# A change to a kernel

A Trainium2 kernel in raw Bass. Each change is traced through the code before it is run; then its result is given, and at the end why.

## The inputs

From the reference program:

~~~python
D_MODEL = 1024
BATCH = 1
SEQ = 512
DEPTH = 2
N_MIXERS = 2
N_SSD_LAYERS = (DEPTH + N_MIXERS - 1) // N_MIXERS
N_LRU_LAYERS = DEPTH // N_MIXERS
SSD_EXPAND = 2
SSD_D_INNER = SSD_EXPAND * D_MODEL
SSD_HEADDIM = 64
SSD_HEADS = SSD_D_INNER // SSD_HEADDIM
SSD_GROUPS = 4
SSD_HPG = SSD_HEADS // SSD_GROUPS
SSD_D_STATE = 128
SSD_CONV = 4
SSD_CHUNK = 128
SSD_CONV_DIM = SSD_D_INNER + 2 * SSD_GROUPS * SSD_D_STATE
SSD_IN_DIM = SSD_D_INNER + SSD_CONV_DIM + SSD_HEADS
LRU_WIDTH = 1280
LRU_HEADS = 10
LRU_BLOCK = LRU_WIDTH // LRU_HEADS
LRU_CONV = 4
LRU_C = 8.0
D_FF = 4 * D_MODEL
FFN_CONV = 3
EPS = 1e-6
N_EVEN = (DEPTH + 1) // 2
N_ODD = DEPTH // 2
HGRN_DIM = D_MODEL // 2
HGRN_HEAD_DIM = 128
HGRN_HEADS = HGRN_DIM // HGRN_HEAD_DIM
HGRN_CHUNK = 64
S5_DIM = D_MODEL - HGRN_DIM
S5_GROUP = 16
S5_GROUPS = S5_DIM // S5_GROUP
S5_STATE = 64
S5_DT_MIN = 1e-3
S5_DT_MAX = 1e-1
EVEN_IN = 4 * HGRN_DIM + S5_DIM
MLA_HEADS = 8
MLA_Q_RANK = 384
MLA_KV_RANK = 256
def setup_inputs(seed=0):
    out = dict(first_inputs(seed))
    for name, value in second_inputs(seed + 1).items():
        if name != "x":
            out[name + "_2"] = value
    return out
def setup_inputs(seed=0):
    import zlib
    import numpy as np
    out = dict(_drawn_inputs(seed))
    spreads = {}
    factors = {'ssd_conv_b': 3.292,
     'lru_b_gx': 8.0,
     'lru_b_ga': 8.0,
     'lru_b_out': 3.267,
     'ffn_conv_b': 3.815,
     'norm_mix_g_2': 6.161,
     'norm_ffn_g_2': 5.36,
     'final_norm_g_2': 8.309,
     'hgrn_lb_logits_2': 3.295,
     'hgrn_norm_g_2': 8.0,
     's5_a_re_2': 64.0,
     's5_a_im_2': 64.0,
     's5_log_dt_2': 64.0,
     's5_b_re_2': 64.0,
     's5_b_im_2': 64.0,
     's5_c_re_2': 64.0,
     's5_c_im_2': 64.0,
     's5_b_glu_2': 46.584,
     'mla_q_norm_g_2': 8.0,
     'mla_kv_norm_g_2': 8.0,
     'ffn_conv_b_2': 7.817}
    for name, (base, spread) in spreads.items():
        noise = np.random.default_rng([zlib.crc32(name.encode()), seed]).standard_normal(out[name].shape)
        drawn = base * np.exp(spread * noise) if base else spread * noise
        out[name] = __import__('jax').numpy.asarray(drawn.astype(out[name].dtype))
    for name, factor in factors.items():
        out[name] = (out[name] * factor).astype(out[name].dtype)
    return out
~~~

## The kernel

This version passes the check below. Parts that the changes do not touch are left out, as marked.

~~~python
import math
from contextlib import ExitStack
import numpy as np
import concourse.bass as bass
from concourse import mybir
from concourse.alu_op_type import AluOpType as ALU
ACT = mybir.ActivationFunctionType
F32 = mybir.dt.float32
F32R = mybir.dt.float32r
I32 = mybir.dt.int32
AX = mybir.AxisListType
P = 128
T = 512
D = 1024
KD = D // P
NC = T // P
# ... lines 17 to 22 left out
NL = LRU_W // P
# ... lines 24 to 30 left out
RING = 5
# ... lines 32 to 34 left out
NEG = -3.0e38
# ... lines 36 to 47 left out
NCOL = _n
NGAIN = COL["final_g"]
LRU_ORDER = [("lru_a", 5, 1024), ("lru_g0", 1, 512), ("lru_b", 2, 1024), ("lru_g1", 1, 512), ("lru_c", 2, 1024),
# ... lines 51 to 57 stand in the diff
    *LRU_ORDER, ("lru_out", 16, 640),
# ... lines 59 to 65 stand in the diff
for _name, _k, _w in SEGMENTS:
    UNIT0[_name] = _n
    WIDTH += [_w] * _k
    _n += _k
UNITS = _n
TILES = [
    ("ssd_dt", 1, 1, 1), ("ssd_xbc", 24, 1, 1), ("ssd_z", 16, 1, 1), ("ssd_out", 8, 2, 1),
    ("f0_up0", 32, 1, 1), ("f0_dn0", 8, 2, 1), ("f0_up1", 32, 1, 1), ("f0_dn1", 8, 2, 1),
    *((_n, 4, 1, 4) if _n[4] == "g" else (_n, _k, 1, 1) for _n, _k, _ in LRU_ORDER), ("lru_out", 8, 2, 1),
# ... lines 75 to 86 stand in the diff
    PART0[_name] = _n
    for _t in range(_k):
        _banks = BANKS.get(_name, range(4))
# ... lines 90 to 98 left out
def wait(eng, sem, value):
    if not isinstance(value, int) or value > 0:
        eng.wait_ge(sem, value)
class Chain:
    def __init__(self, eng, sem, n=0):
        self.eng, self.sem, self.n = eng, sem, n
    def __call__(self, ins):
        ins.then_inc(self.sem, 1)
        self.n += 1
        return self.n
    def sync(self):
        self.eng.wait_ge(self.sem, self.n)
    def link(self, ins):
        self(ins)
        self.sync()
        return self.n
def build_program(nc, dram, out_dram):
    ctx = ExitStack()
    with ctx:
        KB = 1024
# ... lines 119 to 128 stand in the diff
        BIG, M_, H_ = place["big"], place["m"], place["h"]
        def at(name, offset, shape, dt=F32):
            return nc.alloc_sbuf_tensor_at(name, list(shape), dt, offset=offset)
        cols = at("cols", place["cols"], [P, NCOL])
        ident = at("ident", place["ident"], [P, P])
        ones = at("ones", place["ones"], [P, P])
        mask_r = at("mask_r", place["mask_r"], [P, P], F32R)
# ... lines 136 to 142 stand in the diff
        h_hi = at("h_hi", H_, [P, KD, T], F32R)
        h_lo = at("h_lo", H_ + 16 * KB, [P, KD, T], F32R)
        mT = at("mT", M_, [P, KD, T])
        raw = at("raw", place["raw"], [P, RING, 1024])
        whi = at("whi", place["whi"], [P, RING, 1024], F32R)
        wlo = at("wlo", place["raw"], [P, RING, 1024], F32R)
        SCR = BIG + 76 * KB
        sqb = at("sqb", SCR, [P, 2, T])
        ntmp = at("ntmp", SCR + 4 * KB, [P, 2, T])
        rms = at("rms", SCR + 8 * KB, [P, T])
        inv = at("inv", SCR + 10 * KB, [P, T])
        nacc = at("nacc", place["nacc"], [P, T])
# ... lines 155 to 159 left out
        zr = at("zr", place["zr"], [P, T])
# ... lines 161 to 192 left out
        lam8 = at("lam8", place["lam8"], [P, 4, NL])
# ... lines 194 to 212 left out
        mm = at("mm", BIG + 16 * KB, [P, 2, 2, 2, 4, S5L])
# ... lines 214 to 225 left out
        s5k = at("s5k", BIG + 58 * KB, [P, 2, 2, 4])
        od = at("od", BIG, [P, 7, T])
        cq_hi = at("cq_hi", BIG + 14 * KB, [P, 3, T], F32R)
# ... lines 229 to 242 stand in the diff
        stat = at("stat", SCR + 8 * KB, [P, 4, 32])
        bank = [ctx.enter_context(nc.psum_tensor(f"bank{b}", [P, T], F32)) for b in range(8)]
        def sem(name):
            return ctx.enter_context(nc.semaphore(name))
        w_in = [sem(f"w_in{s}") for s in range(RING)]
        hi_done = sem("hi_done")
        split_done = sem("split_done")
        done = sem("done")
        bank_free = [sem(f"bank_free{b}") for b in range(8)]
        c_in, c_rest = sem("c_in"), sem("c_rest")
        x_in = [sem(f"x_in{k}") for k in range(0, KD, 2)]
        consts = sem("consts")
        out_sem = sem("out_sem")
        n_sq, n_mm, n_rms, n_inv, n_t, n_hi, n_lo = (sem("n_" + s) for s in ("sq", "mm", "rms", "inv", "t", "hi", "lo"))
        s_sq, s_acc, s_mm, s_rms, s_inv = (sem("s_" + s) for s in ("sq", "acc", "mm", "rms", "inv"))
        p_hi, p_lo, b_t, x_new = (sem("p_" + s) for s in ("high", "low", "t", "x"))
        def w(eng, s, v):
            wait(eng, s, v)
        def split_hi(u):
# ... lines 262 to 268 left out
            act.activation(whi[:, s, 0:WIDTH[u]], raw[:, s, 0:WIDTH[u]], ACT.Copy).then_inc(hi_done, 1)
        class Stage:
# ... lines 271 to 273 left out
            def bank(self, t):
                return bank[PLACE[self.name, t][0]]
            def free(self, t):
                return bank_free[PLACE[self.name, t][0]]
            def split_ahead(self, k):
                split_hi(self.u0 + k + RING)
            def unit_ready(self, eng, k):
                w(eng, done, UNIT_END[self.u0 + k])
            def tile_ready(self, eng, t):
                w(eng, done, self.part0 + (t + 1) * self.q)
# ... lines 284 to 286 left out
            def freed(self, eng, t):
                b, n = PLACE[self.name, t]
                w(eng, bank_free[b], n + 1)
            def all_freed(self, eng, banks):
                for b in banks:
                    w(eng, bank_free[b], USED[self.name][b])
            def pe_tile(self, pe, t, rhs, ready=None):
# ... lines 294 to 297 left out
                for q, blocks in enumerate(self.ks):
# ... lines 299 to 301 left out
                    for b in range(blocks):
                        if ready is not None:
                            ready(kt)
                        hi, lo = rhs(kt)
# ... lines 306 to 311 left out
        def pe_first(pe, tiles, rhs, ready):
# ... lines 313 to 316 left out
            for kt in range(n):
                ready(kt)
                hi, lo = rhs(kt)
                for st, t in tiles:
# ... lines 321 to 323 left out
                    wh, wl = whi[:, s, b * P:b * P + P], wlo[:, s, b * P:b * P + P]
                    out = st.bank(t)[:]
                    pe.matmul(out, wh, hi, start=kt == 0, stop=False)
                    pe.matmul(out, wh, lo, start=False, stop=False)
                    last = pe.matmul(out, wl, hi, start=False, stop=kt == n - 1)
                    if kt == n - 1:
                        last.then_inc(done, st.q)
# ... lines 331 to 337 stand in the diff
        def col(name, k=0, n=1):
            c = COL[name] + k
            if isinstance(c, int):
                return cols[:, c:c + n]
            return cols[:, bass.ds(c, n)]
        class Norm:
            count = dict(sq=0, mm=0, rms=0, t=0, hi=0)
# ... lines 345 to 356 left out
            def act(self, act, ready):
                for k in range(self.K):
                    ready(act, k)
                    w(act, n_mm, self.m0 + k - 1)
                    act.activation(sqb[:, (self.sq0 + k) % 2, :], self.squared(k), ACT.Square).then_inc(n_sq, 1)
                w(act, n_mm, self.m0 + self.K)
                w(act, n_inv, self.r0)
                act.activation(rms[:], bank[7][:], ACT.Sqrt, bias=eps[:], scale=1.0 / self.n).then_inc(n_rms, 1)
                if self.mode == "split":
                    for k in range(self.K):
                        w(act, n_t, self.t0 + k + 1)
                        act.activation(self.hi(k), ntmp[:, (self.t0 + k) % 2, :], ACT.Copy).then_inc(n_hi, 1)
            def pe(self, pe):
                for k in range(self.K):
                    w(pe, n_sq, self.sq0 + k + 1)
                    pe.matmul(bank[7][:], ones[:], sqb[:, (self.sq0 + k) % 2, :], start=k == 0,
                              stop=k == self.K - 1).then_inc(n_mm, 1)
            def dve(self, dve):
                w(dve, n_rms, self.r0 + 1)
                w(dve, n_t, self.t0)
                dve.reciprocal(inv[:], rms[:]).then_inc(n_inv, 1)
                w(dve, n_inv, self.r0 + 1)
                def low(k):
                    w(dve, n_hi, self.h0 + k + 1)
                    dve.tensor_tensor(self.lo(k), ntmp[:, (self.t0 + k) % 2, :], self.hi(k).bitcast(F32),
                                      ALU.subtract).then_inc(n_lo, 1)
                for k in range(self.K):
                    b = (self.t0 + k) % 2
                    if self.mode == "split" and k >= 2:
                        w(dve, n_lo, self.h0 + k - 1)
                    if self.mode == "split" and k < 2:
                        w(dve, n_lo, self.h0)
                    dst = self.src(k) if self.mode == "final" else ntmp[:, b, :]
                    dve.scalar_tensor_tensor(out=dst, in0=self.src(k), scalar=self.gain(k), in1=inv[:],
                                             op0=ALU.mult, op1=ALU.mult).then_inc(n_t, 1)
                    if self.mode == "split" and k >= 1:
                        low(k - 1)
                if self.mode == "split":
                    low(self.K - 1)
            def lo_ready(self, pe, k):
                w(pe, n_lo, self.h0 + k + 1)
# ... lines 398 to 407 left out
        class Stat:
            count = 0
# ... lines 410 to 412 left out
            def square(self, act, k, src):
# ... lines 414 to 419 left out
                act.activation(sqb[:, k % 2, :], src, ACT.Square).then_inc(s_sq, 1)
# ... lines 421 to 434 left out
            def pe(self, pe):
                pe.wait_ge(s_acc, 6 * self.i + 6)
                w(pe, s_rms, self.i)
                pe.matmul(bank[7][:], ones[:], nacc[:], start=True, stop=False)
                pe.wait_ge(s_sq, 8 * self.i + 8)
                pe.matmul(bank[7][:], ones[:], sqb[:, 1, :], start=False, stop=True).then_inc(s_mm, 1)
            def inverse_ready(self, eng):
                eng.wait_ge(s_inv, self.i + 1)
        class Post:
            count = 0
# ... lines 445 to 459 left out
        class Pre:
            count = 0
# ... lines 462 to 473 left out
            def lo_ready(self, pe, k):
                pe.wait_ge(p_lo, self.h0 + k + 1)
            def act(self, act, last):
                def keep(k):
                    self.lo_ready(act, k)
                    act.activation(xT[:, k, :], self.x(k), ACT.Copy)
                    self.stat.square(act, k, self.x(k))
                for k in range(KD):
                    self.post.x_ready(act, k)
                    self.act_high(act, k)
                    if k:
                        keep(k - 1)
                    if k == 4:
                        last.split_ahead(KD * last.q - 1)
                keep(KD - 1)
                self.stat.root(act, ipre[:])
            def dve(self, dve):
                for k in range(KD):
                    self.dve_low(dve, k)
# ... lines 493 to 511 left out
        class FFN:
            count = 0, 0
# ... lines 514 to 525 left out
            def pe(self, pe):
                for a in range(2):
                    up, dn = self.up[a], self.dn[a]
                    if a == 0:
                        self.norm.pe_first(pe, [(up, t) for t in range(3)])
                    for t in range(3 if a == 0 else 0, 2 * self.pairs[a]):
                        up.pe_tile(pe, t, rhs_h)
                    for t in range(KD):
                        dn.pe_tile(pe, t, lambda kt: (act_hi[:, kt, :], act_lo[:, kt, :]),
                                   (lambda kt: up.freed(pe, 2 * kt + 1)) if t == 0 else None)
            def act(self, act, down=None):
                func = ACT.Gelu_apprx_tanh if self.kind == "gelu" else ACT.Silu
                for a in range(2):
                    up, dn, prev = self.up[a], self.dn[a], self.prev[a]
                    for j in range(self.pairs[a]):
# ... lines 541 to 544 left out
                        act.activation(bg[:], tg[:, e, :], ACT.Identity, bias=self.prm_col(j + prev, 3),
                                       scale=self.prm_col(j + prev, 2)).then_inc(self.tap, 1)
# ... lines 547 to 549 left out
                        if self.taps == 2:
                            act.wait_ge(self.u, i * 2 + 2)
                            act.activation(bv[:], tv[:, e, :], ACT.Identity, bias=self.prm_col(j + prev, 7),
                                           scale=self.prm_col(j + prev, 6)).then_inc(self.tap, 1)
# ... lines 554 to 561 left out
            def dve(self, dve, after=None):
                for a in range(2):
                    up, dn, prev = self.up[a], self.dn[a], self.prev[a]
                    def low(j):
                        dve.wait_ge(self.hi, self.p0 + j + prev + 1)
                        dve.tensor_tensor(act_lo[:, j, :], up.bank(2 * j + 1)[:], act_hi[:, j, :].bitcast(F32),
                                          ALU.subtract).then_inc(up.free(2 * j + 1), 1)
                    def conv(dst, src, j, v):
# ... lines 570 to 574 left out
                        dve.wait_ge(self.c1, n + 1)
# ... lines 576 to 600 left out
                    for t in range(KD):
                        dn.tile_ready(dve, t)
                        dst = (xT if onto_x else mT)[:, t, :]
                        if onto_x or a == 1:
                            dve.tensor_tensor(dst, dn.bank(t)[:], dst, ALU.add).then_inc(dn.free(t), 1)
                        else:
                            dve.tensor_copy(dst, dn.bank(t)[:]).then_inc(dn.free(t), 1)
# ... lines 608 to 637 left out
        def residual_pre_dve(dve, st, pre):
            for t in range(KD):
                st.tile_ready(dve, t)
                dve.tensor_tensor(xT[:, t, :], xT[:, t, :], st.bank(t)[:], ALU.add).then_inc(st.free(t), 1)
            pre.dve(dve)
        s_u, s_tap, s_c1 = sem("conv_u"), sem("conv_tap"), sem("conv_c")
        dt_act, dt_dve = sem("dt_act"), sem("dt_dve")
        act_own, dve_own = sem("act_own"), sem("dve_own")
        tr_dt = sem("tr_dt")
        tr_x, xdt_ok, z_scaled, z_tanh, z_gate = (sem(s) for s in ("tr_x", "xdt_ok", "z_scaled", "z_tanh", "z_gate"))
        g_cb, g_bt, g_cbm, g_bn, g_xdd, g_ds, g_ent = (
            sem("g_" + s) for s in ("cb", "bt", "cbm", "bn", "xdd", "ds", "ent"))
        p_sel, p_cs, p_E, p_S, p_c2, p_ec, p_off, p_om, p_xd, p_y, p_ev, p_g = (
            sem("p_" + s) for s in ("sel", "cs", "E", "S", "c2", "ec", "off", "om", "xd", "y", "ev", "g"))
        gn_sq, gn_mm, gn_ln, gn_inv, gn_n, gn_hi, gn_lo, gn_acc = n_sq, n_mm, n_rms, n_inv, n_t, n_hi, n_lo, sem("n_acc")
        Norm.count = dict(sq=NX, mm=SSD_G, rms=SSD_G, t=NX, hi=NX)
        l_u, l_x, l_sg, l_tap, l_hi, l_lo = (sem("l_" + s) for s in ("scaled", "x", "sg", "tap", "hi", "lo"))
        l_lam, l_a, l_sq, l_q, l_s, l_y, l_h, l_ph, l_pl = (
            sem("l_" + s) for s in ("lam", "a", "a2", "q", "s", "y", "h", "prod_hi", "prod_lo"))
        norm0 = pre("mix_pre", 0)
        post0 = post("mix_post", 0)
        def chunk(t3, c):
            return t3[:, c * P:(c + 1) * P]
# ... lines 661 to 667 stand in the diff
                for n, src in enumerate((csT, dtT, dd[:, 1, :])):
                    for c in range(NC):
                        last = pe.transpose(bank[4][:, (n * NC + c) * 32:(n * NC + c) * 32 + 32],
                                            src[0:32, c * P:(c + 1) * P], ident[0:32, 0:32])
                last.then_inc(tr_dt, 1)
                pe.wait_ge(dt_dve, 4)
                pe.matmul(bank[5][:, 0:P], ones[0:32, :], diag[:].rearrange("p a b -> p (a b)"), start=True,
# ... lines 675 to 685 left out
            def z_blocks(n):
                for _, b in zip(range(n), z_next):
# ... lines 688 to 692 left out
                    hi, lo = rhs_h(kt)
# ... lines 694 to 816 left out
        def lam_dve(dve, own):
            lam = col("lru_lam", 0, NL)
            v0, u, v, ln = (lam8[:, n, :] for n in range(4))
            bias = col("lru_bgx", 0, 2 * NL)
# ... lines 821 to 832 left out
        def ssd_act(act, own):
# ... lines 834 to 874 left out
            for t in range(24):
                dt_step(t)
                act.wait_ge(s_u, t + 1)
                act.activation(st.bank(t)[:], ctap[:, t % 2, :], ACT.Identity, bias=col("ssd_conv", t * 5 + 4),
                               scale=col("ssd_conv", t * 5 + 3)).then_inc(s_tap, 1)
# ... lines 880 to 1104 left out
        def lru_pe(pe):
            def tiles(first, end):
# ... lines 1107 to 1134 left out
        def lru_act(act, own):
# ... lines 1136 to 1153 left out
            def decay(k):
                l_gate[k // 2].freed(act, 2 * (k % 2) + 1)
                own.link(act.activation(lth[:, k, :], ga[:, k, :], ACT.Tanh, bias=lam8[:, 1, k:k + 1],
                                        scale=lam8[:, 1, k:k + 1]))
                act.activation(ga[:, k, :], ga[:, k, :], ACT.Exp, bias=lam8[:, 0, k:k + 1],
                               scale=lam8[:, 0, k:k + 1]).then_inc(l_a, 1)
# ... lines 1160 to 1346 left out
        def even_pe(pe):
# ... lines 1348 to 1418 left out
            def s5_out(m, r, n_even):
                t0 = (m - 1) * S5L
# ... lines 1421 to 1517 left out
        def even_dve(dve, own):
# ... lines 1519 to 1533 left out
            def scale(t):
                st.tile_ready(dve, t)
                b = st.bank(t)[:]
                if t // 4 in (1, 4):
                    dve.tensor_tensor(b, b, ipre[:], ALU.mult).then_inc(e_u, 1)
                else:
                    dve.tensor_tensor(ev[:, t, :], b, ipre[:], ALU.mult).then_inc(st.free(t), 1)
# ... lines 1541 to 1707 left out
        def s5_angles(dve, own):
# ... lines 1709 to 1715 left out
            dve.engine_nop().then_inc(v_prm, 1)
        def s5_coefficients(dve, own):
# ... lines 1718 to 1738 left out
            dve.engine_nop().then_inc(v_prm, 1)
        def s5_pool(pool):
# ... lines 1741 to 1753 left out
            cos, sin = tab[:, 0], tab[:, 1]
            first = [t[:, :, 0] for t in (cos, sin)]
            t0, t1_ = ptmp[:, 0], ptmp[:, 1]
# ... lines 1757 to 1776 left out
            pool.tensor_tensor(bbara[:, 0], bbara[:, 0], t0, ALU.subtract).then_inc(v_bb, 1)
            pool.tensor_tensor(bbara[:, 1], bbara[:, 1], t1_, ALU.add).then_inc(v_bb, 1)
            pool.wait_ge(v_bb, 2)
            t0, t1_ = ptmp2[:, 0], ptmp2[:, 1]
            products((cca[:, 0], cc[:, 0], wide(8)), (t0, cc[:, 1], wide(9)), (cca[:, 1], cc[:, 1], wide(8)),
                     (t1_, cc[:, 0], wide(9)))
# ... lines 1783 to 1795 stand in the diff
        x_out = sem("x_out")
        SCALE = 192.0 ** -0.5
        NA = MLA_H * NC
        def small_stage_pe(pe, st, tiles, per_unit, kts, operands, ready):
            for t in range(tiles):
                st.pe_start(pe, t)
                u, j = t // per_unit, t % per_unit
                s = (st.u0 + u) % RING
                if j == 0:
                    pe.wait_ge(split_done, st.u0 + u + 1)
                for kt in range(kts):
                    if t == 0:
                        ready(kt)
                    (ah, al), (bh, bl) = operands(s, j, kt, t)
                    out = st.bank(t)[:]
                    pe.matmul(out, ah, bh, start=kt == 0, stop=False)
# ... lines 1812 to 1825 stand in the diff
            st = stage["od_in"]
# ... lines 1827 to 1856 stand in the diff
                for c in range(n % NC + 1):
                    last = pe.transpose(chunk(bank[6 + n % 2], c), chunk(prb[:, n % 2, :], c), ident[:])
                last.then_inc(a_t, 1)
# ... lines 1860 to 1878 left out
            st = stage["od_out"]
            pe.wait_ge(a_ol, MLA_H)
            for t in range(8):
                st.pe_tile(pe, t, rhs_h)
        def mla_act(act, own):
            st = stage["od_in"]
# ... lines 1885 to 1900 stand in the diff
            for n in range(NA + 2):
# ... lines 1902 to 1913 stand in the diff
                    high((n - 2) // NC)
            residual_pre_act(act, stage["od_out"], ffn_pre3)
        def mla_dve(dve, own):
            st = stage["od_in"]
            dve.wait_ge(a_pos, 16)
            own.link(dve.tensor_copy(ang[:, 0, :], pos_i[:]))
            own.link(dve.tensor_scalar(ang[:, 0, :], ang[:, 0, :], col("freq"), None, ALU.mult))
            reduced(dve, own, trig[:, 0, :], ang[:, 1, :], ang[:, 0, :], False)
            reduced(dve, own, trig[:, 1, :], ang[:, 1, :], ang[:, 0, :], True)
            dve.engine_nop().then_inc(a_ang, 1)
            norm3.stat.inverse_ready(dve)
# ... lines 1925 to 1967 stand in the diff
                dve.wait_ge(a_oh, h + 1)
                dve.tensor_tensor(h_lo[:, h, :], bank[h % 2][:], h_hi[:, h, :].bitcast(F32), ALU.subtract).then_inc(a_ol, 1)
            row_max(0)
            for n in range(NA + 2):
                if n + 1 < NA:
                    row_max(n + 1)
                if n < NA:
                    L = (n % NC + 1) * P
# ... lines 1976 to 2003 left out
                sp.dma_start(out_dram[:, k, :], xT[:, k, :]).then_inc(out_sem, 16)
            sp.wait_ge(out_sem, 16 * KD)
        @block_ctx.gpsimd
# ... lines 2007 to 2032 stand in the diff
                    s, n = u % RING, WIDTH[u]
                    pool.wait_ge(hi_done, u + 1)
                    pool.tensor_tensor(wlo[:, s, 0:n], raw[:, s, 0:n], whi[:, s, 0:n].bitcast(F32), ALU.subtract)\
# ... lines 2036 to 2065 left out
            def square_sum(j):
                pool.wait_ge(gn_sq, j + 1)
                pool.tensor_tensor(nacc[:], nacc[:], sqg[:], ALU.add).then_inc(gn_acc, 1)
# ... lines 2069 to 2168 left out
        def _(act):
# ... lines 2170 to 2173 left out
            for k in range(KD):
                if k < RING:
                    split_hi(k)
# ... lines 2177 to 2183 stand in the diff
            act.activation(sel3[:, 0:32], pre_sel[:], ACT.Copy)
            act.activation(sel3[:, 32:64], pre_sel[:], ACT.Copy, scale=-1.0)
            norm0.stat.root(act, ipre[:])
            ssd_act(act, own)
            ffn_pre0.act(act, stage["ssd_out"])
# ... lines 2189 to 2210 left out
        def _(dve):
            own = Chain(dve, dve_own)
            norm0.dve(dve)
            dve.wait_ge(consts, 12)
# ... lines 2215 to 2246 left out
def _layout(a):
# ... lines 2248 to 2261 left out
        for h, (lo, hi) in enumerate(((0, 12), (12, 22))):
# ... lines 2263 to 2276 left out
    r1, r2 = oin[:, 640:672], oin[:, 672:704]
    seg["od_in"] = _pack(np.concatenate([oin[:, 0:640]] + [r1] * 4 + [r2] * 4, axis=1), (8,))
    uq = a["mla_w_uq_2"][0].reshape(384, 8, 192)
# ... lines 2280 to 2283 left out
    uv = ukv[:, :, 128:256].reshape(2, P, 2, 512).transpose(2, 1, 0, 3)
# ... lines 2285 to 2309 left out
    c2 = np.stack([a["s5_c_re_2"][0], a["s5_c_im_2"][0]]).transpose(0, 1, 3, 2)
# ... lines 2311 to 2330 left out
~~~

## The check

Each version is built for the chip and then run in the instruction-level simulator with its race detector on. The run must end, and the outputs must be finite and agree with the reference within bounds. A version can fail by a data race, a semaphore race, a deadlock, NaN or inf, wrong values, a read of memory that it has not written, or a refusal by the build. The simulator fills memory that was never written with NaN and refuses most reads of bytes that still belong to an earlier tile. The race detector takes semaphore waits and drains, with what follows from them, as order. Queue order serves between TensorE's matmuls and transposes, except in the row-tile case below; on another engine it does not order a compute instruction's write after an earlier compute instruction's read, whatever the distance. It also counts as data races, when nothing orders them, two engines on one PSUM bank and 32-partition quadrant, reads included; two matmuls from different row tiles of one tiling mode into one bank and quadrant; and two Pool instructions in which different Q7 cores both read or both write the same 16 partitions, the cores being counted from each operand's start partition. A wait on an engine's compute instruction covers its earlier compute instructions. Most reads of SBUF or PSUM bytes last written under another tensor's name are refused, padding included.

## Change 1, to the kernel above

~~~diff
--- before.py
+++ after.py
@@ -51,7 +51,8 @@
              ("lru_g2", 1, 512), ("lru_d", 1, 1024), ("lru_g3", 1, 512), ("lru_e", 2, 1024), ("lru_g4", 1, 512),
              ("lru_f", 8, 1024)]
 SOURCE = {"lru_a": ("lru_in", 10), "lru_b": ("lru_in", 15), "lru_c": ("lru_in", 17), "lru_d": ("lru_in", 19),
-          "lru_e": ("lru_in", 0), "lru_f": ("lru_in", 2), **{f"lru_g{g}": ("lru_gate", g) for g in range(5)}}
+          "lru_e": ("lru_in", 0), "lru_f": ("lru_in", 2), **{f"lru_g{g}": ("lru_gate", g) for g in range(5)},
+          "uqr": ("uq", 4), "uqn": ("uq", 0)}
 SEGMENTS = [
     ("ssd_dt", 1, 1024), ("ssd_xbc", 24, 1024), ("ssd_z", 16, 1024), ("ssd_out", 16, 1024),
     ("f0_up0", 32, 1024), ("f0_dn0", 16, 1024), ("f0_up1", 32, 1024), ("f0_dn1", 16, 1024),
@@ -59,7 +60,7 @@
     ("f1_up0", 32, 1024), ("f1_dn0", 16, 1024), ("f1_up1", 32, 1024), ("f1_dn1", 16, 1024),
     ("ev_in", 20, 1024), ("glu", 2, 1024), ("ev_out", 8, 1024),
     ("f2_up0", 24, 1024), ("f2_dn0", 16, 768), ("f2_up1", 20, 1024), ("f2_dn1", 16, 640),
-    ("od_in", 7, 1024), ("uq", 6, 768), ("uk", 2, 1024), ("uv", 2, 1024), ("od_out", 8, 1024),
+    ("od_in", 7, 1024), ("uqr", 2, 768), ("uqn", 4, 768), ("uk", 2, 1024), ("uv", 2, 1024), ("od_out", 8, 1024),
     ("f3_up0", 24, 1024), ("f3_dn0", 16, 768), ("f3_up1", 20, 1024), ("f3_dn1", 16, 640),
 ]
 UNIT0, WIDTH, _n = {}, [], 0
@@ -75,12 +76,13 @@
     ("f1_up0", 32, 1, 1), ("f1_dn0", 8, 2, 1), ("f1_up1", 32, 1, 1), ("f1_dn1", 8, 2, 1),
     ("ev_in", 20, 1, 1), ("glu", 4, 1, 2), ("ev_out", 8, 1, 1),
     ("f2_up0", 24, 1, 1), ("f2_dn0", 8, 2, 1), ("f2_up1", 20, 1, 1), ("f2_dn1", 8, 2, 1),
-    ("od_in", 7, 1, 1), ("uq", 12, 1, 2), ("uk", 8, 1, 4), ("uv", 8, 1, 4), ("od_out", 8, 1, 1),
+    ("od_in", 7, 1, 1), ("uqr", 4, 1, 2), ("uqn", 8, 1, 2), ("uk", 8, 1, 4), ("uv", 8, 1, 4), ("od_out", 8, 1, 1),
     ("f3_up0", 24, 1, 1), ("f3_dn0", 8, 2, 1), ("f3_up1", 20, 1, 1), ("f3_dn1", 8, 2, 1),
 ]
 WIDE = {"ev_in", "od_in", *(f"f{f}_up{a}" for f in range(4) for a in range(2))}
 PART0, UNIT_END, PLACE, USED = {}, [], {}, {}
 BANKS = {"ssd_dt": (3,), "ssd_z": (0, 1), "ssd_out": (4, 5, 0, 1), **{_name: range(6) for _name in WIDE}, **{f"lru_g{_g}": (4, 5, 6, 7) for _g in range(5)},
+         "uqn": (4, 5, 0, 2, 1, 3),
          "lru_b": (1, 2), "lru_c": (3, 0), "lru_d": (1,), "lru_e": (2, 3)}
 _n, _used = 0, [0] * 8
 for _name, _k, _q, _p in TILES:
@@ -119,10 +121,10 @@
         base = 16512
         place = {}
         for name, size in (("cols", NCOL * 4 + (-NCOL * 4) % 32), ("ident", 512), ("ones", 512), ("mask_r", 512),
-                           ("neg_diag", 512), ("pair_mask", 512), ("eps", 32), ("x", 16 * KB), ("h", 32 * KB),
+                           ("pair_mask", 512), ("eps", 32), ("x", 16 * KB), ("h", 32 * KB),
                            ("m", 16 * KB), ("raw", 4 * RING * KB), ("whi", 4 * RING * KB), ("nacc", 2 * KB),
                            ("ipre", 2 * KB), ("ident_r", 512), ("sel3", 256), ("sqg", 2 * KB),
-                           ("zr", 2 * KB), ("big", 88 * KB), ("lam8", 160)):
+                           ("zr", 2 * KB), ("big", 88 * KB), ("lam8", 160), ("invc", 32)):
             place[name] = base
             base += size
         assert base <= nc.sbuf_usable_end, base
@@ -136,7 +138,6 @@
         ident_r = at("ident_r", place["ident_r"], [P, P], F32R)
         sel3 = at("sel3", place["sel3"], [P, 64], F32R)
         sqg = at("sqg", place["sqg"], [P, T])
-        neg_diag = at("neg_diag", place["neg_diag"], [P, P])
         pair_mask = at("pair_mask", place["pair_mask"], [P, P], I32)
         eps = at("eps", place["eps"], [P, 1])
         xT = at("xT", place["x"], [P, KD, T])
@@ -229,14 +230,25 @@
         cq_lo = at("cq_lo", BIG + 20 * KB, [P, 3, T], F32R)
         ck_hi = at("ck_hi", BIG + 26 * KB, [P, 2, T], F32R)
         ck_lo = at("ck_lo", BIG + 30 * KB, [P, 2, T], F32R)
-        qT = at("qT", BIG + 34 * KB, [P, 12, T])
-        kT = at("kT", BIG + 60 * KB, [P, 8, T])
+        sq4 = at("sq4", SCR, [P, 4, T])
+        invk = at("invk", M_ + 12 * KB, [P, T])
+        invc = at("invc", place["invc"], [P, NC])
+        q_hi = at("q_hi", BIG + 34 * KB, [P, 8, T], F32R)
+        q_lo = at("q_lo", H_, [P, 8, T], F32R)
+        k_hi = at("k_hi", BIG + 60 * KB, [P, 8, T], F32R)
+        k_lo = at("k_lo", H_ + 16 * KB, [P, 8, T], F32R)
+        qraw = at("qraw", BIG + 50 * KB, [P, 2, 2, T])
+        qp = at("qp", BIG + 2 * KB, [P, 4, T])
+        qp_hi = at("qp_hi", BIG + 14 * KB, [P, 4, T], F32R)
+        qp_lo = at("qp_lo", BIG + 50 * KB, [P, 4, T], F32R)
+        kp = at("kp", BIG + 58 * KB, [P, T])
+        kp_hi = at("kp_hi", BIG + 10 * KB, [P, T], F32R)
+        kp_lo = at("kp_lo", BIG + 12 * KB, [P, T], F32R)
         pos_i = at("pos_i", M_, [P, T], I32)
         ang = at("ang", M_ + 2 * KB, [P, 2, T])
-        trig = at("trig", M_ + 12 * KB, [P, 2, T])
-        rtmp = at("rtmp", H_ + 14 * KB, [P, 2, T])
-        krot = at("krot", H_ + 18 * KB, [P, 2, T])
-        kz = at("kz", BIG, [P, 2, 4, T])
+        trig = at("trig", place["sqg"], [P, 2, T])
+        rtmp = at("rtmp", H_ + 16 * KB, [P, 4, T])
+        trigq = at("trigq", H_ + 24 * KB, [P, 2, T])
         vT = at("vT", M_, [P, NC, 1024])
         prb = at("prb", SCR, [P, 2, T])
         prt = at("prt", SCR + 4 * KB, [P, 2, T])
@@ -331,7 +343,7 @@
                 b += 1
                 if b == tiles[0][0].ks[q]:
                     q, b = q + 1, 0
-        KS = {"ssd_out": (8, 8), "lru_out": (5, 5), **{f"lru_g{g}": (1,) for g in range(5)}, "glu": (4,), "uq": (3,), "uk": (2,), "uv": (2,),
+        KS = {"ssd_out": (8, 8), "lru_out": (5, 5), **{f"lru_g{g}": (1,) for g in range(5)}, "glu": (4,), "uqr": (3,), "uqn": (3,), "uk": (2,), "uv": (2,),
               "f0_dn0": (8, 8), "f0_dn1": (8, 8), "f1_dn0": (8, 8), "f1_dn1": (8, 8),
               "f2_dn0": (6, 6), "f2_dn1": (5, 5), "f3_dn0": (6, 6), "f3_dn1": (5, 5)}
         stage = {name: Stage(name, KS.get(name, (8,)), q, p) for name, _, q, p in TILES}
@@ -661,7 +673,7 @@
         def ssd_pe(pe):
             st, zt = stage["ssd_xbc"], stage["ssd_z"]
             pe_first(pe, [(stage["ssd_dt"], 0), (st, 0), (st, 1)], rhs_h, lambda kt: norm0.lo_ready(pe, kt))
-            pe.wait_ge(consts, 14)
+            pe.wait_ge(consts, 12)
             norm0.stat.pe(pe)
             def natural():
                 pe.wait_ge(dt_act, 5)
@@ -1783,13 +1795,10 @@
             sums((cca[:, 0], cca[:, 0], t0, ALU.add), (cca[:, 1], cca[:, 1], t1_, ALU.subtract))
             own.sync()
             pool.engine_nop().then_inc(v_ca, 1)
-        a_pos, a_ang, a_trig, a_rot, a_kz = (sem("a_" + s) for s in ("pos", "ang", "trig", "rot", "kz"))
+        a_pos, a_ang, a_trig, a_rot, a_dma = (sem("a_" + s) for s in ("pos", "ang", "trig", "rot", "dma"))
         a_s, a_m, a_p, a_n, a_t, a_pt, a_o, a_oh, a_ol = (
             sem("a_" + s) for s in ("s", "m", "p", "n", "t", "pt", "o", "oh", "ol"))
-        qn = Norm(3, lambda k: od[:, k, :], lambda k: col("q_g", k), 384, "split", lambda k: cq_hi[:, k, :],
-                  lambda k: cq_lo[:, k, :])
-        kvn = Norm(2, lambda k: od[:, 3 + k, :], lambda k: col("kv_g", k), 256, "split", lambda k: ck_hi[:, k, :],
-                   lambda k: ck_lo[:, k, :])
+        SQ0, MM0, RMS0, T0, HI0 = (Norm.count[k] for k in ("sq", "mm", "rms", "t", "hi"))
         ffn_pre3 = pre("ffn_g2", 1)
         ffn3 = FFN(3, (12, 10), "silu", "ffn2_1", ffn_pre3)
         final = Stat()
@@ -1812,14 +1821,8 @@
                     pe.matmul(out, ah, bl, start=False, stop=False)
                     last = pe.matmul(out, al, bh, start=False, stop=kt == kts - 1)
                 last.then_inc(done, 1)
-        def small_stage_act(act, st, tiles, per_unit, dst, before=None):
-            for t in range(tiles):
-                st.tile_ready(act, t)
-                if before is not None:
-                    before(t)
-                act.activation(dst(t), st.bank(t)[:], ACT.Copy).then_inc(st.free(t), 1)
-                if t % per_unit == per_unit - 1:
-                    st.split_ahead(t // per_unit)
+        def gain(k):
+            return col("q_g", k) if k < 3 else col("kv_g", k - 3)
         def block(m, s, b):
             return m[:, s, b * P:b * P + P]
         def mla_pe(pe):
@@ -1827,30 +1830,48 @@
             norm3.pe_first(pe, [(st, t) for t in range(3)])
             for t in range(3, 7):
                 st.pe_tile(pe, t, rhs_h)
-                if t == 4:
-                    qn.pe(pe)
-            kvn.pe(pe)
-            small_stage_pe(pe, stage["uq"], 12, 2, 3,
-                           lambda s, j, kt, t: ((block(whi, s, 3 * j + kt), block(wlo, s, 3 * j + kt)),
-                                                (cq_hi[:, kt, :], cq_lo[:, kt, :])), lambda kt: qn.lo_ready(pe, kt))
+            for k in range(3):
+                pe.wait_ge(n_sq, SQ0 + k + 1)
+                last = pe.matmul(bank[7][:], ones[:], sq4[:, k, :], start=k == 0, stop=k == 2)
+            last.then_inc(n_mm, 1)
+            pe.wait_ge(n_sq, SQ0 + 5)
+            pe.matmul(bank[6][:], ones[:], sq4[:, 3, :], start=True, stop=False)
+            pe.matmul(bank[6][:], ones[:], nacc[:], start=False, stop=True).then_inc(n_mm, 1)
+            def q_operands(s, j, kt, t):
+                return (block(whi, s, 3 * j + kt), block(wlo, s, 3 * j + kt)), (cq_hi[:, kt, :], cq_lo[:, kt, :])
+            small_stage_pe(pe, stage["uqr"], 4, 2, 3, q_operands, lambda kt: pe.wait_ge(n_lo, HI0 + kt + 1))
+            small_stage_pe(pe, stage["uqn"], 8, 2, 3, q_operands, lambda kt: None)
+            pe.wait_ge(n_inv, RMS0 + 2)
+            for c in range(NC):
+                last = pe.transpose(chunk(bank[7], c), chunk(invk, c), ident[:])
+            last.then_inc(a_t, 1)
             small_stage_pe(pe, stage["uk"], 8, 4, 2,
                            lambda s, j, kt, t: ((block(whi, s, 2 * j + kt), block(wlo, s, 2 * j + kt)),
-                                                (ck_hi[:, kt, :], ck_lo[:, kt, :])), lambda kt: kvn.lo_ready(pe, kt))
+                                                (ck_hi[:, kt, :], ck_lo[:, kt, :])),
+                           lambda kt: pe.wait_ge(n_lo, HI0 + 3 + kt + 1))
             small_stage_pe(pe, stage["uv"], 8, 4, 2,
                            lambda s, j, kt, t: ((chunk(ck_hi[:, kt, :], t % 4), chunk(ck_lo[:, kt, :], t % 4)),
                                                 (whi[:, s, 512 * kt:512 * kt + 512], wlo[:, s, 512 * kt:512 * kt + 512])),
                            lambda kt: None)
+            stage["uqn"].all_freed(pe, (4, 5))
             stage["uv"].all_freed(pe, (0, 1, 2, 3))
             def scores(n):
                 h, b = n // NC, n % NC
                 L = (b + 1) * P
-                if n == 0:
-                    pe.wait_ge(a_kz, 1)
+                r = slice(64 * (h % 2), 64 * (h % 2) + 64)
+                if b == 0:
+                    pe.wait_ge(n_lo, HI0 + 6 + h // 2 + 1)
                 w(pe, a_p, n - 3)
                 o = bank[2 + n % 4][:, 0:L]
-                pe.matmul(o, chunk(qT[:, h, :], b), kT[:, h, 0:L], start=True, stop=False)
-                pe.matmul(o, chunk(qT[:, 8 + h // 4, :], b), kz[:, 0, h % 4, 0:L], start=False, stop=False)
-                pe.matmul(o, chunk(qT[:, 10 + h // 4, :], b), kz[:, 1, h % 4, 0:L], start=False, stop=True).then_inc(a_s, 1)
+                qh, ql = chunk(q_hi[:, h, :], b), chunk(q_lo[:, h, :], b)
+                ph, pl = chunk(qp_hi[r, h // 2, :], b), chunk(qp_lo[r, h // 2, :], b)
+                pe.matmul(o, qh, k_hi[:, h, 0:L], start=True, stop=False)
+                pe.matmul(o, qh, k_lo[:, h, 0:L], start=False, stop=False)
+                pe.matmul(o, ql, k_hi[:, h, 0:L], start=False, stop=False)
+                pe.matmul(o, ph, kp_hi[r, 0:L], start=False, stop=False)
+                pe.matmul(o, ph, kp_lo[r, 0:L], start=False, stop=False)
+                pe.matmul(o, pl, kp_hi[r, 0:L], start=False, stop=False)
+                pe.matmul(chunk(bank[2 + n % 4], b), mask_r[:], ident_r[:], start=False, stop=True).then_inc(a_s, 1)
             def transposed(n):
                 w(pe, a_n, n + 1)
                 w(pe, a_pt, n - 1)
@@ -1885,16 +1906,51 @@
             act.dma_start(pos_i[:], dram["positions"].broadcast_to((P, T))).then_inc(a_pos, 16)
             for t in range(7):
                 st.split_ahead(t)
-                if t == 2:
+                if t == 1:
                     act.wait_ge(a_ang, 1)
                     act.activation(trig[:], trig[:], ACT.Sin).then_inc(a_trig, 1)
-                if t == 3:
-                    qn.act(act, lambda a, k: st.freed(a, k))
-            kvn.act(act, lambda a, k: st.freed(a, 3 + k))
-            small_stage_act(act, stage["uq"], 12, 2, lambda t: qT[:, t, :])
-            small_stage_act(act, stage["uk"], 8, 4, lambda t: kT[:, t, :])
-            small_stage_act(act, stage["uv"], 8, 4, lambda t: vT[:, t % 4, 512 * (t // 4):512 * (t // 4) + 512],
-                            lambda t: act.wait_ge(a_kz, 1) if t == 3 else None)
+                if t >= 2:
+                    k = t - 2
+                    st.freed(act, k)
+                    hi = cq_hi[:, k, :] if k < 3 else ck_hi[:, k - 3, :]
+                    act.activation(hi, od[:, k, :], ACT.Copy, scale=gain(k)).then_inc(n_hi, 1)
+                    act.activation(sq4[:, k, :] if k < 4 else nacc[:], od[:, k, :], ACT.Square).then_inc(n_sq, 1)
+            for n, (b, width) in enumerate(((7, 384), (6, 256))):
+                act.wait_ge(n_mm, MM0 + n + 1)
+                act.activation(bank[b][:], bank[b][:], ACT.Ln, bias=eps[:], scale=1.0 / width).then_inc(n_rms, 1)
+            act.wait_ge(n_rms, RMS0 + 2)
+            act.activation(inv[:], bank[7][:], ACT.Exp, scale=-0.5).then_inc(n_inv, 1)
+            act.activation(invk[:], bank[6][:], ACT.Exp, scale=-0.5).then_inc(n_inv, 1)
+            act.wait_ge(a_rot, 1)
+            act.activation(kp_hi[:], kp[:], ACT.Copy).then_inc(n_hi, 1)
+            stage["uqr"].split_ahead(0)
+            stage["uqr"].split_ahead(1)
+            for m in range(2):
+                act.wait_ge(a_rot, m + 2)
+                for n in range(2):
+                    for j in range(4):
+                        act.dma_start(qp[64 * (j % 2) + 32 * n:64 * (j % 2) + 32 * n + 32, 2 * m + j // 2, :],
+                                      qraw[32 * j:32 * j + 32, m, n, :]).then_inc(a_dma, 16)
+            def halves(st, dst, per_unit, t0):
+                for t in range(8):
+                    act.wait_ge(n_t, t0 + t + 1)
+                    act.activation(dst[:, t, :], st.bank(t)[:], ACT.Copy).then_inc(n_hi, 1)
+                    if t % per_unit == per_unit - 1:
+                        st.split_ahead(t // per_unit)
+            halves(stage["uqn"], q_hi, 2, T0)
+            act.wait_ge(a_t, 1)
+            own.link(act.activation(invc[:], bank[7][:, 0:T:P], ACT.Copy))
+            halves(stage["uk"], k_hi, 4, T0 + 8)
+            for k in range(4):
+                act.wait_ge(a_dma, 128 * (k // 2 + 1))
+                act.activation(qp_hi[:, k, :], qp[:, k, :], ACT.Copy).then_inc(n_hi, 1)
+            st = stage["uv"]
+            for t in range(8):
+                st.tile_ready(act, t)
+                act.activation(vT[:, t % 4, 512 * (t // 4):512 * (t // 4) + 512], st.bank(t)[:], ACT.Copy,
+                               scale=invc[:, t % 4:t % 4 + 1]).then_inc(st.free(t), 1)
+                if t % 4 == 3:
+                    st.split_ahead(t // 4)
             def high(h):
                 act.wait_ge(a_o, NC * h + NC)
                 act.activation(h_hi[:, h, :], bank[h % 2][:], ACT.Copy).then_inc(a_oh, 1)
@@ -1902,12 +1958,12 @@
                 if n < NA:
                     L = (n % NC + 1) * P
                     act.wait_ge(a_m, n + 1)
-                    w(act, a_t, n - 1)
+                    w(act, a_t, n if n > 1 else 0)
                     act.activation(prb[:, n % 2, 0:L], bank[2 + n % 4][:, 0:L], ACT.Exp, bias=stat[:, 1, n:n + 1],
                                    scale=SCALE, accum_out=stat[:, 2, n:n + 1]).then_inc(a_p, 1)
                 if 1 <= n <= NA:
                     L = ((n - 1) % NC + 1) * P
-                    act.wait_ge(a_t, n)
+                    act.wait_ge(a_t, n + 1)
                     w(act, a_o, n - 2)
                     act.activation(prt[:, (n - 1) % 2, 0:L], bank[6 + (n - 1) % 2][:, 0:L], ACT.Copy).then_inc(a_pt, 1)
                 if n >= 2 and (n - 2) % NC == NC - 1:
@@ -1925,43 +1981,76 @@
             def scale(t):
                 st.tile_ready(dve, t)
                 dve.tensor_tensor(od[:, t, :], st.bank(t)[:], ipre[:], ALU.mult).then_inc(st.free(t), 1)
-            for t in range(5):
+            def low_c(k):
+                lo = cq_lo[:, k, :] if k < 3 else ck_lo[:, k - 3, :]
+                hi = cq_hi[:, k, :] if k < 3 else ck_hi[:, k - 3, :]
+                dve.wait_ge(n_hi, HI0 + k + 1)
+                dve.scalar_tensor_tensor(out=lo, in0=od[:, k, :], scalar=gain(k), in1=hi.bitcast(F32), op0=ALU.mult,
+                                         op1=ALU.subtract).then_inc(n_lo, 1)
+            for t in range(7):
                 scale(t)
-            qn.dve(dve)
-            scale(5)
-            scale(6)
-            kvn.dve(dve)
+                if t >= 3:
+                    low_c(t - 3)
+            low_c(4)
             dve.wait_ge(a_trig, 1)
             sin, cos = trig[:, 0, :], trig[:, 1, :]
-            def rotate(o1, o2, r1, r2, in_place):
-                a, b = rtmp[:, 0, :], rtmp[:, 1, :]
-                own(dve.tensor_tensor(a, r1, sin, ALU.mult))
-                own(dve.tensor_tensor(b, r2, sin, ALU.mult))
+            a, b, c1, c2 = (rtmp[:, n, :] for n in range(4))
+            st.freed(dve, 6)
+            for o, r, f in ((a, od[:, 5, :], sin), (c1, od[:, 5, :], cos), (b, od[:, 6, :], sin), (c2, od[:, 6, :], cos)):
+                own(dve.tensor_tensor(o, r, f, ALU.mult))
+            own.sync()
+            for n in range(4):
+                r = slice(32 * n, 32 * n + 32)
+                if n % 2 == 0:
+                    ins = dve.tensor_tensor(kp[r, :], c1[r, :], b[r, :], ALU.subtract)
+                else:
+                    ins = dve.tensor_tensor(kp[r, :], c2[r, :], a[r, :], ALU.add)
+                own(ins)
+            own.sync()
+            dve.engine_nop().then_inc(a_rot, 1)
+            dve.wait_ge(n_inv, RMS0 + 1)
+            for n in range(2):
+                own(dve.tensor_tensor(trigq[:, n, :], trig[:, n, :], inv[:], ALU.mult))
+            own.sync()
+            sin, cos = trigq[:, 0, :], trigq[:, 1, :]
+            ur = stage["uqr"]
+            for m in range(2):
+                r1, r2 = ur.bank(m), ur.bank(2 + m)
+                ur.tile_ready(dve, 2 + m)
+                own(dve.tensor_tensor(a, r1[:], sin, ALU.mult))
+                dve.tensor_tensor(c1, r1[:], cos, ALU.mult).then_inc(ur.free(m), 1)
+                own(dve.tensor_tensor(b, r2[:], sin, ALU.mult))
+                dve.tensor_tensor(c2, r2[:], cos, ALU.mult).then_inc(ur.free(2 + m), 1)
                 own.sync()
-                own(dve.tensor_tensor(o1, r1, cos, ALU.mult))
-                own(dve.tensor_tensor(o2, r2, cos, ALU.mult))
+                ur.freed(dve, m)
+                ur.freed(dve, 2 + m)
+                own(dve.tensor_tensor(qraw[:, m, 0, :], c1, b, ALU.subtract))
+                own(dve.tensor_tensor(qraw[:, m, 1, :], c2, a, ALU.add))
                 own.sync()
-                own(dve.tensor_tensor(o1, o1, b, ALU.subtract))
-                own(dve.tensor_tensor(o2, o2, a, ALU.add))
-                own.sync()
-            st.freed(dve, 6)
-            rotate(krot[:, 0, :], krot[:, 1, :], od[:, 5, :], od[:, 6, :], False)
-            uq = stage["uq"]
-            uq.unit_ready(dve, 5)
-            own.link(dve.memset(kz[:], 0.0))
-            for j in range(4):
-                for n in range(2):
-                    r = slice(32 * j, 32 * j + 32)
-                    own(dve.tensor_copy(kz[r, n, j, :], krot[r, n, :]))
-            uq.freed(dve, 11)
-            for m in range(2):
-                rotate(qT[:, 8 + m, :], qT[:, 10 + m, :], qT[:, 8 + m, :], qT[:, 10 + m, :], True)
-            dve.engine_nop().then_inc(a_kz, 1)
+                dve.engine_nop().then_inc(a_rot, 1)
+            dve.wait_ge(n_hi, HI0 + 6)
+            dve.tensor_tensor(kp_lo[:], kp[:], kp_hi[:].bitcast(F32), ALU.subtract).then_inc(n_lo, 1)
+            def scaled_halves(st, t0, h0, factor, hi, lo):
+                def low(t):
+                    dve.wait_ge(n_hi, h0 + t + 1)
+                    dve.tensor_tensor(lo[:, t, :], st.bank(t)[:], hi[:, t, :].bitcast(F32), ALU.subtract)\
+                        .then_inc(st.free(t), 1)
+                for t in range(8):
+                    st.tile_ready(dve, t)
+                    dve.tensor_tensor(st.bank(t)[:], st.bank(t)[:], factor, ALU.mult).then_inc(n_t, 1)
+                    if t:
+                        low(t - 1)
+                low(7)
+            scaled_halves(stage["uqn"], T0, HI0 + 6, inv[:], q_hi, q_lo)
+            dve.wait_ge(n_inv, RMS0 + 2)
+            scaled_halves(stage["uk"], T0 + 8, HI0 + 14, invk[:], k_hi, k_lo)
+            for k in range(4):
+                dve.wait_ge(n_hi, HI0 + 22 + k + 1)
+                dve.tensor_tensor(qp_lo[:, k, :], qp[:, k, :], qp_hi[:, k, :].bitcast(F32), ALU.subtract).then_inc(n_lo, 1)
             def row_max(n):
                 b = n % NC
                 s = bank[2 + n % 4]
                 dve.wait_ge(a_s, n + 1)
-                own.link(dve.tensor_tensor(chunk(s, b), chunk(s, b), neg_diag[:], ALU.add))
                 own.link(dve.reduce_max(stat[:, 0, n:n + 1], s[:, 0:(b + 1) * P], axis=AX.X))
                 dve.tensor_scalar(stat[:, 1, n:n + 1], stat[:, 0, n:n + 1], -SCALE, None, ALU.mult).then_inc(a_m, 1)
             def low(h):
@@ -2007,26 +2096,23 @@
         def _(pool):
             pm = nacc[:, 0:P]
             pool.memset(ident[:], 0.0).then_inc(consts, 1)
-            pool.memset(neg_diag[:], 0.0).then_inc(consts, 1)
             pool.memset(pre_mask[:], 0.0).then_inc(consts, 1)
             pool.memset(pm, 1.0).then_inc(consts, 1)
             pool.memset(ones[:], 1.0).then_inc(consts, 1)
             pool.memset(eps[:], EPS).then_inc(consts, 1)
-            pool.wait_ge(consts, 6)
+            pool.wait_ge(consts, 5)
             pool.affine_select(out=ident[:], in_=ident[:], compare_op=ALU.not_equal, fill=1.0, base=0, pattern=[[-1, P]],
                                channel_multiplier=1).then_inc(consts, 1)
-            pool.affine_select(out=neg_diag[:], in_=neg_diag[:], compare_op=ALU.is_ge, fill=NEG, base=0,
-                               pattern=[[-1, P]], channel_multiplier=1).then_inc(consts, 1)
             pool.affine_select(out=pre_mask[:], in_=pre_mask[:], compare_op=ALU.is_ge, fill=-2.0 ** 100, base=0,
                                pattern=[[1, P]], channel_multiplier=-1).then_inc(consts, 1)
             pool.affine_select(out=pm, in_=pm, compare_op=ALU.is_ge, fill=0.0, base=0, pattern=[[1, P]],
                                channel_multiplier=-1).then_inc(consts, 1)
-            pool.wait_ge(consts, 10)
+            pool.wait_ge(consts, 8)
             pool.memset(nacc[0:64, 64:P], 0.0).then_inc(consts, 1)
-            pool.wait_ge(consts, 11)
+            pool.wait_ge(consts, 9)
             pool.tensor_copy(pair_mask[:], pm).then_inc(consts, 1)
             pool.tensor_tensor(pre_sel[:], ident[:, 0:32], ident[:, 32:64], ALU.add).then_inc(consts, 1)
-            pool.wait_ge(consts, 13)
+            pool.wait_ge(consts, 11)
             pool.tensor_tensor(pre_sel[:], pre_sel[:], ident[:, 64:96], ALU.add).then_inc(consts, 1)
             def lows(first, end):
                 for u in range(first, end):
@@ -2177,7 +2263,7 @@
                 act.wait_ge(x_in[k // 2], 16)
                 norm0.act_high(act, k)
                 norm0.stat.square(act, k, xT[:, k, :])
-            act.wait_ge(consts, 14)
+            act.wait_ge(consts, 12)
             act.wait_ge(c_rest, 16)
             act.activation(mask_r[:], pre_mask[:], ACT.Copy)
             act.activation(ident_r[:], ident[:], ACT.Copy)
~~~

### Trace

1. Hunks in order.
- SOURCE, SEGMENTS, TILES and KS split "uq" into "uqr" (2 units, 4 tiles) and "uqn" (4 units, 8 tiles, banks 4,5,0,2,1,3).
- SBUF: `neg_diag` (512 B) goes and `invc` (32 B) comes. New names are `sq4`, `invk`, `q_hi/lo`, `k_hi/lo`, `qraw`, `qp*`, `kp*`, `trigq`; `trig` and `rtmp` move.
- `consts` waits become 12. Semaphore `a_kz` becomes `a_dma`. The `qn`/`kvn` norms are open-coded on n_sq, n_mm, n_rms, n_inv, n_t, n_hi, n_lo.
- PE: deferred normalisation, 7 score matmuls, mask by matmul, four extra transposes into bank 7.
- ACT: splits, 16 DMAs from `qraw` to `qp`, scaled V. DVE: rotation, split lows, no `neg_diag` add.
- Pool: `neg_diag` instructions removed.

2. Constants. Five memsets give 5, three selects give 8, one memset 9, copy and add 11, last add 12. The printed Pool waits are 5, 8, 9, 11. DVE keeps `dve.wait_ge(consts, 12)`, which 12 still reaches and which now covers all. The SBUF total shrinks by 480 B.

3. Weights. Old tiles 8,9 were r1 and 10,11 r2, in units 4,5. `"uqr": ("uq", 4)` makes uqr tiles 0,1 = r1 and 2,3 = r2, as `ur.bank(m)`, `ur.bank(2 + m)` read them. od_in `split_ahead` 0..6 reaches both uqr units and uqn 0..2; uqr splits 0 and 1 reach uqn3 and uk0; uqn splits begin at uk1. Each follows the previous unit, with no gap.

4. Do the open-coded counts agree? n_hi: c gives HI0+5, kp_hi +6, q +14, k +22, qp +26. DVE bases are HI0+6, HI0+14, HI0+22. n_lo: 5 lows, kp_lo makes 6, and q/k lows increment `st.free(t)` instead; four qp lows make 10. PE waits `HI0 + 6 + h // 2 + 1`: 7 for h=0, 10 for h=7. They match. n_t is T0+8 after uqn and T0+16 after uk. n_mm gets two increments, awaited as MM0+1 and MM0+2.

5. a_t now starts at 1 because of the invk transposes. ACT reads bank 6/7 for n-1 after `a_t >= n + 1`, exactly transposed(n-1). Reuse of prb for n needs transposed(n-2), count n, and the code asks for n when n > 1. Good.

6. Is the DVE rotation ordered? `rtmp` and `trigq` lie in old h_lo. DVE has waited for od_in tile 6, so PE has read h. For m=1, `a` and `b` are rewritten after `own.sync()` covers both reads; c1 and c2 writes are covered by `ur.freed` on both banks. kp starts at partitions 0,32,64,96, with both inputs in one quadrant.

7. Overlays. `qp` is BIG+2..10 KiB, which is od 1..4. ACT's reads are covered by its n_rms wait, DVE's by its own waits before a_rot. kp_hi/kp_lo take od 5,6 after the synced rotation. qp_hi covers cq_hi and cq_lo[0] after every uqn tile is complete. invk shares bytes with vT[:,3,0:512]; the first such write follows n_t = T0+16 and a_t = 1. trig fills sqg plus zr, 4 KiB; the printed sqg user is the gated norm sum, and zr's users are left out.

8. Late overlays: `h_hi[:, h, :]` lands on q_lo[:,h] and `h_lo[:, h, :]` on k_lo[:,h]. ACT writes after `a_o >= NC * h + NC`, when all scores of head h are over; other heads use other slots. Closed.

9. Banks. In uqn, DVE scales bank t while ACT copies bank t-1; low(t-1) waits for that copy. Scores start after (4,5) of uqn and 0..3 of uv are freed. Rows 0:64 and 64:128 alternate by head; head 1 returns to bank 2 only at n=4, after `a_p >= 1`, so the two row tiles are ordered through ACT.

10. Mask: `mask_r[p, f]` is -2^100 where f < p. With it stationary and identity moving, out[i,j] = mask_r[j,i], masked where j > i. It is causal and finite. The diagonal chunk was already written by the start=True group.

11. Maths. Q's inverse enters through `inv` and trigq, K's through invk, V's through invc, one value per token. kp rows are r1', r2', r1', r2'. The DMA puts head 4m+j at half j%2, slot 2m+j//2, which equals h%2, h//2. It fits the slice r.

12. The DMA semaphore. ACT runs `for m in range(2): act.wait_ge(a_rot, m + 2)` and issues 8 DMAs per m, each `.then_inc(a_dma, 16)`. m=0 contributes 128 and m=1 another 128. Between the batches only a_rot is awaited, which DVE raises; nothing waits on a_dma. Both batches can therefore be in flight.

13. The consumer: `act.wait_ge(a_dma, 128 * (k // 2 + 1))`, so k=0 and 1 wait for 128. All 16 DMAs are already issued by then, up to 256. Can 128 be met with m=0 unfinished? Per the Trainium skill's page on DMA bandwidth and descriptors, each DMA's +16 arrives as separate engine completions, completion is not FIFO per issuing engine, and two in-flight DMAs sharing a semaphore can pass an early wait. For instance seven m=0 DMAs (112), 15 engine completions of the eighth and an early one of an m=1 DMA give 128, while the eighth m=0 DMA still writes qp[:,1].

14. Does another line order it? Between issue and wait, ACT waits on n_t and a_t, from DVE and PE, neither of which looks at a_dma. Elapsed time is not order. For k=2,3 the value 256 is the full total and sound.

15. Consequence: `act.activation(qp_hi[:, k, :], qp[:, k, :], ...)` for k=0,1 may read qp before its DMA lands, and DVE's `qp_lo[:, 0..1]` overwrites qraw[:,0] while an m=0 DMA may still read it. The root is a wait that different increments can meet; the data race follows from it.

16. Deadlock: PE's uqr needs n_lo HI0+1..3 and bank 0 freed by DVE's tile 6. DVE's kp comes before uqr and needs trig and od_in's tiles 5 and 6. ACT splits uqn3 and uk0 before blocking on a_rot 2. The printed lines show no cycle.

17. Weighing. Counts, overlays, masks and layout hold. The fault expected first is the intermediate a_dma wait of 128 with both batches issued, forecast as a semaphore race. The residual doubt is whether the checker takes same-queue DMAs as completing in order.

Verdict before the run: it fails with a semaphore race (chance of passing: 36 in 100).

### Result

The version failed with a semaphore race.

~~~text
SemaphoreRace: Activation (I-20466) waits for semaphore $245 a_dma >= 128, which can be met by Activation (I-20395) (incremented it to 16), Activation (I-20396) (incremented it to 32), Activation (I-20397) (incremented it to 48), Activation (I-20398) (incremented it to 64), Activation (I-20399) (incremented it to 80), Activation (I-20400) (incremented it to 96), Activation (I-20401) (incremented it to 112), Activation (I-20402) (incremented it to 128) and also by Activation (I-20404) (incremented it to 144), Activation (I-20405) (incremented it to 160), Activation (I-20406) (incremented it to 176), Activation (I-20407) (incremented it to 192), Activation (I-20408) (incremented it to 208), Activation (I-20409) (incremented it to 224), Activation (I-20410) (incremented it to 240), Activation (I-20411) (incremented it to 256): on hardware the wait may pass after either.
~~~

## Trying a fix

Step 13 found it: I-20466 waits for `a_dma >= 128`, meant for I-20395 to I-20402 (m=0), while I-20404 to I-20411 (m=1) can supply increments too. The repair must count all 16 DMAs: 16 * 16 = 256, for every k.

~~~diff
--- before.py
+++ after.py
@@ -1943,5 +1943,5 @@
             halves(stage["uk"], k_hi, 4, T0 + 8)
             for k in range(4):
-                act.wait_ge(a_dma, 128 * (k // 2 + 1))
+                act.wait_ge(a_dma, 256)
                 act.activation(qp_hi[:, k, :], qp[:, k, :], ACT.Copy).then_inc(n_hi, 1)
             st = stage["uv"]
~~~

The semaphore can reach 256 only when all 16 DMAs have landed, so no subset meets the wait. It also orders every read of `qraw` before the `qp_lo` writes. No space or count changes. A deadlock is not expected, because both batches are issued before the wait and need only `a_rot`. The remaining risk is a fault in the score matmuls or late overlays that this message hid. Chance of passing: 83 in 100.

The patched version passed the check.

The pass confirms that 256 leaves no second set of increments to meet the wait, and that the hidden fault the forecast feared does not show in the simulator; the patched version was not run on a chip. The patch cures the fault. It gives up the overlap of the copies for k = 0 and 1 with the m = 1 DMAs; a separate semaphore for each m would keep it, untested here.

## Why change 1 failed

The rule that decides the case is in the Trainium skill's page on DMA bandwidth and descriptors: completion is not FIFO per issuing engine, and DMAs in flight on one semaphore can fill an earlier DMA's count. Before the change no DMA stood here: DVE's `rotate` wrote `qT` in place, and `a_kz` passed it on to PE.

By the page's account a chip could be harmed too: `qp_hi` for k = 0 or 1 could be copied from `qp` bytes not yet landed (not run).

The trace in hindsight. The forecast of the trace was right, by the real cause. Steps 12 and 13 decided it, and the message lists the same two groups of eight. Step 7 left the users of `zr` open, since their lines are not printed; that the patched version passed settles this for the simulator. The result also closes step 17's doubt for this wait: the checker does not take the increments of these same-queue DMAs on `a_dma` as landing in order. The data race that step 15 derives, on `qp` and `qraw`, was not reported; the patched version does not have it, since it waits for the full total before the first read of `qp`.

To carry over. When a change puts several DMA batches on one semaphore, check each wait below the final total: unless the earlier batch was waited for before the later one was issued, of the waits on that semaphore only one for the full total proves that a given DMA has landed.
